# PEER down projection reorganised to put tokens on PSUM partitions, with evacuation through the row ring and a transpose back

A Trainium2 kernel in raw Bass, reviewed for correctness before it was run.

## The reference

~~~python
import jax, jax.numpy as jnp
from jax import lax
import numpy as np
D_MODEL = 1024
BATCH = 1
SEQ = 512
DEPTH = 2
CHUNK = 64
N_MIXERS = 2
N_A_LAYERS = (DEPTH + 1) // 2
N_B_LAYERS = DEPTH // 2
RMS_EPS = 1e-6
A_HEADS = 16
A_HEAD_DIM = D_MODEL // A_HEADS
A_KV_RANK = D_MODEL // 4
A_IDX_HEADS = 8
A_IDX_DIM = 64
A_TOPK_MAX = 256
A_QBLOCK = 128
A_SPLITS = [A_HEADS * A_HEAD_DIM,
            A_HEADS * A_HEAD_DIM + A_KV_RANK,
            A_HEADS * A_HEAD_DIM + A_KV_RANK + A_IDX_HEADS * A_IDX_DIM,
            A_HEADS * A_HEAD_DIM + A_KV_RANK + A_IDX_HEADS * A_IDX_DIM + A_IDX_DIM]
A_IN_COLS = A_SPLITS[-1] + A_IDX_HEADS
B_K_HEADS = 8
B_V_HEADS = 16
B_HEAD_DIM = 128
B_CONV = 4
B_KEY_WIDTH = B_K_HEADS * B_HEAD_DIM
B_VAL_WIDTH = B_V_HEADS * B_HEAD_DIM
B_CONV_WIDTH = 2 * B_KEY_WIDTH + B_VAL_WIDTH
B_IN_COLS = B_CONV_WIDTH + B_VAL_WIDTH + 2 * B_V_HEADS
P_HEADS = 8
P_N_KEYS = 128
P_N_EXPERTS = P_N_KEYS * P_N_KEYS
P_QUERY_DIM = 256
P_HALF = P_QUERY_DIM // 2
P_TOPK = 16
P_TOKEN_BLOCK = 128
kernel_name = "hybrid_dsa_gdn_peer_adaln"
def rms_norm(x, gain=None):
    xf = x.astype(jnp.float32)
    y = xf * lax.rsqrt(jnp.mean(xf * xf, axis=-1, keepdims=True) + RMS_EPS)
    if gain is not None:
        y = y * gain.astype(jnp.float32)
    return y.astype(x.dtype)
def l2_norm(x):
    xf = x.astype(jnp.float32)
    return xf * lax.rsqrt(jnp.sum(xf * xf, axis=-1, keepdims=True) + RMS_EPS)
def modulate(h, shift, scale):
    return h * (1.0 + scale[:, None, :]) + shift[:, None, :]
def dsa_mixer(h, w_in, kv_norm, w_uk, w_uv, w_out):
    b, t, _ = h.shape
    proj = h @ w_in
    q, c_kv, q_idx, k_idx, w_idx = jnp.split(proj, A_SPLITS, axis=-1)
    q = q.reshape(b, t, A_HEADS, A_HEAD_DIM)
    c_kv = rms_norm(c_kv, kv_norm)
    q_lat = jnp.einsum('bthd,rhd->bthr', q, w_uk) * (A_HEAD_DIM ** -0.5)
    q_idx = q_idx.reshape(b, t, A_IDX_HEADS, A_IDX_DIM)
    w_idx = w_idx * ((A_IDX_HEADS ** -0.5) * (A_IDX_DIM ** -0.5))
    n_sel = min(A_TOPK_MAX, t // 4)
    key_chunk = jnp.arange(t) // CHUNK
    def block(i):
        start = i * A_QBLOCK
        qi = lax.dynamic_slice_in_dim(q_idx, start, A_QBLOCK, axis=1)
        wi = lax.dynamic_slice_in_dim(w_idx, start, A_QBLOCK, axis=1)
        ql = lax.dynamic_slice_in_dim(q_lat, start, A_QBLOCK, axis=1)
        q_chunk = (start + jnp.arange(A_QBLOCK)) // CHUNK
        admissible = key_chunk[None, :] <= q_chunk[:, None]
        raw = jax.nn.relu(jnp.einsum('bqhd,bsd->bqhs', qi, k_idx))
        score = jnp.einsum('bqh,bqhs->bqs', wi, raw).astype(jnp.float32)
        score = jnp.where(admissible[None], score, -jnp.inf)
        top_val, top_idx = lax.top_k(score, n_sel)
        valid = jnp.isfinite(top_val)
        c_sel = jax.vmap(lambda cb, ib: cb[ib])(c_kv, top_idx)
        logits = jnp.einsum('bqhr,bqkr->bqhk', ql, c_sel).astype(jnp.float32)
        logits = jnp.where(valid[:, :, None, :], logits, -jnp.inf)
        p = jax.nn.softmax(logits, axis=-1).astype(h.dtype)
        o_lat = jnp.einsum('bqhk,bqkr->bqhr', p, c_sel)
        return jnp.einsum('bqhr,rhd->bqhd', o_lat, w_uv)
    out = lax.map(block, jnp.arange(t // A_QBLOCK))
    out = out.transpose(1, 0, 2, 3, 4).reshape(b, t, A_HEADS * A_HEAD_DIM)
    return out @ w_out
def chunk_gated_delta_rule(q, k, v, g, beta):
    b, t, nh, dk = q.shape
    dv = v.shape[-1]
    n = t // CHUNK
    f32 = jnp.float32
    def to_chunks(a):
        return a.astype(f32).reshape(b, n, CHUNK, nh, -1).transpose(0, 3, 1, 2, 4)
    def to_chunks_s(a):
        return a.astype(f32).reshape(b, n, CHUNK, nh).transpose(0, 3, 1, 2)
    q = to_chunks(q) * (dk ** -0.5)
    k = to_chunks(k)
    v = to_chunks(v)
    beta = to_chunks_s(beta)
    g = jnp.cumsum(to_chunks_s(g), axis=-1)
    tril = jnp.tril(jnp.ones((CHUNK, CHUNK), bool))
    strict = jnp.tril(jnp.ones((CHUNK, CHUNK), bool), -1)
    decay = jnp.exp(jnp.where(tril, g[..., :, None] - g[..., None, :], -jnp.inf))
    k_beta = k * beta[..., None]
    a_low = jnp.where(strict, jnp.einsum('bhncd,bhnsd->bhncs', k_beta, k) * decay, 0.0)
    lhs = a_low + jnp.eye(CHUNK, dtype=f32)
    rhs = jnp.concatenate([v * beta[..., None], k_beta * jnp.exp(g)[..., None]], axis=-1)
    sol = lax.linalg.triangular_solve(lhs, rhs, left_side=True, lower=True, unit_diagonal=True)
    u, w = sol[..., :dv], sol[..., dv:]
    attn = jnp.where(tril, jnp.einsum('bhncd,bhnsd->bhncs', q, k) * decay, 0.0)
    def step(state, inp):
        q_i, k_i, u_i, w_i, g_i, a_i = inp
        v_new = u_i - jnp.einsum('bhcd,bhde->bhce', w_i, state)
        o = jnp.einsum('bhcd,bhde->bhce', q_i * jnp.exp(g_i)[..., None], state) + \
            jnp.einsum('bhcs,bhse->bhce', a_i, v_new)
        g_last = g_i[..., -1]
        state = state * jnp.exp(g_last)[..., None, None] + jnp.einsum(
            'bhcd,bhce->bhde', k_i * jnp.exp(g_last[..., None] - g_i)[..., None], v_new)
        return state, o
    xs = tuple(jnp.moveaxis(a, 2, 0) for a in (q, k, u, w, g, attn))
    state0 = jnp.zeros((b, nh, dk, dv), f32)
    _, o = lax.scan(step, state0, xs)
    return o.transpose(1, 0, 3, 2, 4).reshape(b, t, nh, dv)
def gated_deltanet_mixer(h, w_in, conv_w, a_log, dt_bias, out_norm, w_out):
    b, t, _ = h.shape
    proj = h @ w_in
    qkv, z, beta_raw, a_raw = jnp.split(
        proj, [B_CONV_WIDTH, B_CONV_WIDTH + B_VAL_WIDTH, B_CONV_WIDTH + B_VAL_WIDTH + B_V_HEADS], axis=-1)
    qkv = lax.conv_general_dilated(qkv, conv_w.astype(qkv.dtype), window_strides=(1,),
                                   padding=[(B_CONV - 1, 0)],
                                   dimension_numbers=('NWC', 'WIO', 'NWC'),
                                   feature_group_count=B_CONV_WIDTH)
    qkv = jax.nn.silu(qkv)
    q, k, v = jnp.split(qkv, [B_KEY_WIDTH, 2 * B_KEY_WIDTH], axis=-1)
    rep = B_V_HEADS // B_K_HEADS
    q = jnp.repeat(l2_norm(q.reshape(b, t, B_K_HEADS, B_HEAD_DIM)), rep, axis=2)
    k = jnp.repeat(l2_norm(k.reshape(b, t, B_K_HEADS, B_HEAD_DIM)), rep, axis=2)
    v = v.reshape(b, t, B_V_HEADS, B_HEAD_DIM)
    beta = jax.nn.sigmoid(beta_raw.astype(jnp.float32))
    g = -jnp.exp(a_log.astype(jnp.float32)) * jax.nn.softplus(
        a_raw.astype(jnp.float32) + dt_bias.astype(jnp.float32))
    o = chunk_gated_delta_rule(q, k, v, g, beta)
    z = z.reshape(b, t, B_V_HEADS, B_HEAD_DIM).astype(jnp.float32)
    o = rms_norm(o, out_norm) * jax.nn.silu(z)
    return o.reshape(b, t, B_VAL_WIDTH).astype(h.dtype) @ w_out
def peer_ffn(h, w_q, sub_keys, u_tab, v_tab):
    b, t, d = h.shape
    n_tok = b * t
    x = h.reshape(n_tok, d)
    q = (x @ w_q).reshape(n_tok, P_HEADS, 2, P_HALF)
    s = jnp.einsum('nhpc,hpkc->nhpk', q, sub_keys).astype(jnp.float32)
    v1, i1 = lax.top_k(s[:, :, 0], P_TOPK)
    v2, i2 = lax.top_k(s[:, :, 1], P_TOPK)
    cand = (v1[..., :, None] + v2[..., None, :]).reshape(n_tok, P_HEADS, P_TOPK * P_TOPK)
    cand_idx = (i1[..., :, None] * P_N_KEYS + i2[..., None, :]).reshape(n_tok, P_HEADS, P_TOPK * P_TOPK)
    top_s, pos = lax.top_k(cand, P_TOPK)
    expert = jnp.take_along_axis(cand_idx, pos, axis=-1)
    gate = jax.nn.softmax(top_s, axis=-1).astype(h.dtype)
    n_blk = n_tok // P_TOKEN_BLOCK
    def blk(args):
        xb, eb, gb = args
        u = jnp.take(u_tab, eb, axis=0)
        act = jax.nn.gelu(jnp.einsum('td,thkd->thk', xb, u), approximate=False)
        vv = jnp.take(v_tab, eb, axis=0)
        return jnp.einsum('thk,thkd->td', gb * act, vv)
    y = lax.map(blk, (x.reshape(n_blk, P_TOKEN_BLOCK, d),
                      expert.reshape(n_blk, P_TOKEN_BLOCK, P_HEADS, P_TOPK),
                      gate.reshape(n_blk, P_TOKEN_BLOCK, P_HEADS, P_TOPK)))
    return y.reshape(b, t, d)
def setup_inputs(seed: int = 0) -> dict:
    key = jax.random.key(seed)
    ks = jax.random.split(key, 20)
    nrm = jax.random.normal
    D = D_MODEL
    dt = jnp.exp(jax.random.uniform(ks[10], (N_B_LAYERS, B_V_HEADS),
                                    minval=float(np.log(1e-3)), maxval=float(np.log(0.1))))
    return {
        "x": nrm(ks[0], (BATCH, SEQ, D), jnp.float32),
        "c": nrm(ks[1], (BATCH, D), jnp.float32),
        "a_w_in": nrm(ks[2], (N_A_LAYERS, D, A_IN_COLS)) * D ** -0.5,
        "a_kv_norm": 1.0 + 0.02 * nrm(ks[3], (N_A_LAYERS, A_KV_RANK)),
        "a_w_uk": nrm(ks[4], (N_A_LAYERS, A_KV_RANK, A_HEADS, A_HEAD_DIM)) * A_KV_RANK ** -0.5,
        "a_w_uv": nrm(ks[5], (N_A_LAYERS, A_KV_RANK, A_HEADS, A_HEAD_DIM)) * A_KV_RANK ** -0.5,
        "a_w_out": nrm(ks[6], (N_A_LAYERS, A_HEADS * A_HEAD_DIM, D)) * (A_HEADS * A_HEAD_DIM) ** -0.5,
        "b_w_in": nrm(ks[7], (N_B_LAYERS, D, B_IN_COLS)) * D ** -0.5,
        "b_conv": nrm(ks[8], (N_B_LAYERS, B_CONV, 1, B_CONV_WIDTH)) * B_CONV ** -0.5,
        "b_a_log": jnp.log(jax.random.uniform(ks[9], (N_B_LAYERS, B_V_HEADS), minval=1.0, maxval=16.0)),
        "b_dt_bias": dt + jnp.log(-jnp.expm1(-dt)),
        "b_out_norm": 1.0 + 0.02 * nrm(ks[11], (N_B_LAYERS, B_HEAD_DIM)),
        "b_w_out": nrm(ks[12], (N_B_LAYERS, B_VAL_WIDTH, D)) * B_VAL_WIDTH ** -0.5,
        "p_w_q": nrm(ks[13], (DEPTH, D, P_HEADS * P_QUERY_DIM)) * D ** -0.5,
        "p_sub_keys": nrm(ks[14], (DEPTH, P_HEADS, 2, P_N_KEYS, P_HALF)) * P_HALF ** -0.5,
        "p_u": nrm(ks[15], (DEPTH, P_N_EXPERTS, D)) * D ** -0.5,
        "p_v": nrm(ks[16], (DEPTH, P_N_EXPERTS, D)),
        "ada_w": nrm(ks[17], (DEPTH, D, 6 * D)) * (0.5 * D ** -0.5),
        "ada_b": 0.02 * nrm(ks[18], (DEPTH, 6 * D)),
        "final_norm": 1.0 + 0.02 * nrm(ks[19], (D,)),
    }
def reference(x, c, a_w_in, a_kv_norm, a_w_uk, a_w_uv, a_w_out, b_w_in, b_conv, b_a_log,
              b_dt_bias, b_out_norm, b_w_out, p_w_q, p_sub_keys, p_u, p_v, ada_w, ada_b,
              final_norm):
    cond = jax.nn.silu(c)
    for layer in range(DEPTH):
        mod = cond @ ada_w[layer] + ada_b[layer]
        sh_m, sc_m, g_m, sh_f, sc_f, g_f = jnp.split(mod, 6, axis=-1)
        h = modulate(rms_norm(x), sh_m, sc_m)
        j = layer // N_MIXERS
        if layer % N_MIXERS == 0:
            mix = dsa_mixer(h, a_w_in[j], a_kv_norm[j], a_w_uk[j], a_w_uv[j], a_w_out[j])
        else:
            mix = gated_deltanet_mixer(h, b_w_in[j], b_conv[j], b_a_log[j], b_dt_bias[j],
                                       b_out_norm[j], b_w_out[j])
        x = x + g_m[:, None, :] * mix
        h = modulate(rms_norm(x), sh_f, sc_f)
        x = x + g_f[:, None, :] * peer_ffn(h, p_w_q[layer], p_sub_keys[layer], p_u[layer], p_v[layer])
    return rms_norm(x, final_norm)
_drawn_inputs = setup_inputs
def setup_inputs(seed=0):
    import zlib
    import numpy as np
    out = dict(_drawn_inputs(seed))
    spreads = {}
    factors = {'a_kv_norm': 3.215, 'b_out_norm': 4.607, 'final_norm': 2.833}
    for name, (base, spread) in spreads.items():
        noise = np.random.default_rng([zlib.crc32(name.encode()), seed]).standard_normal(out[name].shape)
        drawn = base * np.exp(spread * noise) if base else spread * noise
        out[name] = __import__('jax').numpy.asarray(drawn.astype(out[name].dtype))
    for name, factor in factors.items():
        out[name] = (out[name] * factor).astype(out[name].dtype)
    return out
~~~

## The kernel before

This version passed the check below.

Parts that the change does not touch are left out, as marked.

~~~python
import math
from contextlib import ExitStack, contextmanager
import concourse.bass as bass
from concourse import mybir
from concourse.alu_op_type import AluOpType as ALU
F32 = mybir.dt.float32
F32R = mybir.dt.float32r
BF16 = mybir.dt.bfloat16
U32 = mybir.dt.uint32
I32 = mybir.dt.int32
ACT = mybir.ActivationFunctionType
AX = mybir.AxisListType
ds = bass.ds
P = 128
T = 512
TT = T // P
D = 1024
KD = D // P
EPS = 1e-6
CHUNK = 64
HEADS, HD, RANK = 16, 64, 256
IH, ID = 8, 64
NARROW = 32
SEL = min(256, T // 4)
PAIR_STEPS = HEADS // 2 * TT
LAG = 3
HALF = T // 2
LATE = 2 * D // T
HALVES = 4 * D // HALF
C_Q, C_KV, C_QI, C_KI = 0, HEADS * HD, HEADS * HD + RANK, HEADS * HD + RANK + IH * ID
C_WI = C_KI + ID
NEG, TAKEN = -1.0e30, -3.0e38
KH, VH, BD = 8, 16, 128
PAIRS = VH // 2
STEPS = VH // 4 * TT
SOLVES = 7
C_BETA = 2 * KH * BD + 2 * VH * BD
HB = 32
PH, NK, TOPK = 8, 128, 16
PM = 2 * PH
ROWS = [TOPK // (a + 1) for a in range(TOPK)]
NC_ = sum(ROWS)
OFF = [sum(ROWS[:a]) for a in range(TOPK)]
FOURS = range(4, TOPK + 1, 4)
AMONG = [sum(n // (a + 1) for a in range(n)) for n in FOURS]
GB = 64
GQ = NK // 4
U_LAST = 8
TD = T - P
SLOTS = PH * TOPK
RING = 4
U_AHEAD = NK - U_LAST - 4 * (TD // 32)
ROWS_EARLY, ROWS_STEP = 32, 8
UNHELPED, HELPED, ALONE = 3, 8, 5
ROWS_LATE = SLOTS - ROWS_EARLY - ROWS_STEP * (TD // 32)
FREE_AT_START = {"attn_raw": 1, "pack_ready": 1, "amat_ready": 1, "w_ready": 1}
# ... lines 57 to 60 left out
SH_M, SC_M, G_M, SH_F, SC_F, G_F = (KD * n for n in range(6))
# ... lines 62 to 81 left out
class Tally:
    def __init__(self, eng):
        self.eng, self.n, self.loops = eng, {}, []
    def now(self, key):
        v = self.n.get(key, 0)
        for i, per in self.loops:
# ... lines 88 to 105 left out
def hybrid_trunk(nc, x_t, c_t, ada_w, ada_b, a_w_in, a_kv_norm, a_w_uk, a_w_uv, a_w_out, b_w_in, b_conv,
# ... lines 107 to 109 left out
    def sem(name):
        if name not in sems:
            sems[name] = ctx.enter_context(nc.semaphore(name))
        return sems[name]
    def sb(name, shape, dt=F32, where=None):
        return (where or ctx).enter_context(nc.sbuf_tensor(name, shape, dt))
    def dram(name, shape, dt=F32):
        return nc.dram_tensor(name, shape, dt).ap()
    with ctx:
        bank = [ctx.enter_context(nc.psum_tensor(f"bank{b}", [P, T], F32)) for b in range(8)]
# ... lines 120 to 199 left out
        V = sb("V", [P, TT, PM, TOPK], where=stage_)
        I = sb("I", [P, TT, PM, TOPK], where=stage_)
# ... lines 202 to 207 left out
        posf = sb("posf", [P, PH, TOPK], where=stage_)
        eq = [sb(f"eq{q}", [P, PH, 4, n], where=stage_) for q, n in enumerate(AMONG)]
        TS = sb("TS", [P, TT, PH, TOPK], where=stage_)
        E = sb("E", [P, TT, PH, TOPK], where=stage_)
        Ei = sb("Ei", [P, 2, TT * P], I32, where=stage_)
        Ef = V[:, :, :, :].rearrange("p (n t) m k -> p n (t m k)", n=2)
        tsum = sb("tsum", [P, TT * PH], where=stage_)
        iotac = sb("iotac", [P, NC_], where=stage_)
        iotac_i = sb("iotac_i", [P, NC_], I32, where=stage_)
        stage_.close()
        stage_ = ExitStack()
        gst = sb("gst", [P, 2, NK, GB], where=stage_)
        oh = sb("oh", [P, 2, 2, 4, P], where=stage_)
        stage_.close()
        stage_ = ExitStack()
        gg = sb("gg", [P, 2, TD // GB, 4, GB], where=stage_)
        ua = sb("ua", [P, 4, TD], where=stage_)
        W = sb("W", [P, 4, 2, TD], F32R, where=stage_)
        wp = sb("wp", [P, 2, TD], where=stage_)
        stage_.close()
        part.close()
        g_dram = dram("g_scratch", [TD // GB, P, NK, GB])
        act_dram = dram("act_scratch", [NK, P, TD])
        def raw(s):
            if s < 2:
                return w_ring[:, s, :, :]
            return hT[:, 2 * s - 4:2 * s - 2, :].rearrange("p a (b c) -> p (a b) c", c=P)
        def ga(s):
            return hT[:, 4 + s, 0:TD]
        part = ExitStack()
        us = sb("us", [P, 2, 4, TT, P], where=part)
        tri = sb("tri", [P, P], where=part)
        strict = sb("strict", [P, P], where=part)
        decay_last = sb("decay_last", [P, TT, VH], where=part)
        onorm = sb("onorm", [P, 1], where=part)
        w_beta = sb("w_beta", [P, KD, 2 * VH], where=part)
        stage_ = ExitStack()
        hw = sb("hw", [P, 4, 2, KD, P], F32R, where=stage_)
        stage_.close()
        OT = sb("OT", [P, VH, T], where=part)
        solve_ = ExitStack()
        gstat = sb("gstat", [P, 6, TT, VH], where=solve_)
        graw, gcum, eg, ekd, beta, bege = (gstat[:, n, :, :] for n in range(6))
        gtmp = sb("gtmp", [P, 3, TT, VH], where=solve_)
        alog = sb("alog", [P, VH], where=solve_)
        dtb = sb("dtb", [P, VH], where=solve_)
        convw = sb("convw", [P, 2 * KH + VH, 4], where=solve_)
        cy = sb("cy", [P, 2, 4, T], where=solve_)
        sq = sb("sq", [P, 2, T], where=solve_)
        rn = sb("rn", [P, 2, T], where=solve_)
        gsel = sb("gsel", [P, TT, 2], where=solve_)
        BS = sb("BS", [P, 2, TT, P], where=solve_)
        eD = sb("eD", [P, 2, TT, P], where=solve_)
        eDT = sb("eDT", [P, 2, TT, P], where=solve_)
        eG = sb("eG", [P, 2, T], where=solve_)
# ... lines 263 to 267 left out
        SA = sb("SA", [P, 2, HB, HB], where=solve_)
        X = sb("X", [P, 2, HB, HB], where=solve_)
# ... lines 270 to 288 left out
        S = sb("S", [P, 2, 4, P], where=solve_)
# ... lines 290 to 321 left out
        def _(pe):
# ... lines 323 to 335 left out
            def narrow_rows(b, w):
# ... lines 337 to 341 left out
                mm.then_inc(psum_full[b], 1)
            def narrow_columns(b, rows, width):
                take(b)
                for tt in range(TT):
# ... lines 346 to 398 left out
            def attention():
                mark("attn")
                t.turn("h_ready", KD)
                def in_tile(i, b, by_block=False, between=None):
                    s = i % 2
                    pe.wait_ge(sem(f"split_done{s}"), t.turn(f"split{s}") + 2)
                    take(b)
                    for k in range(KD):
# ... lines 407 to 503 left out
                def outputs(hp):
# ... lines 505 to 513 left out
                    mm.then_inc(psum_full[b], 1)
                def out_tile(m, first=0, last=KD):
                    s = m % 2
                    if first == 0:
                        pe.wait_ge(sem(f"split_done{s}"), t.turn(f"split{s}") + 2)
                        take(s)
                    for k in range(first, last):
# ... lines 521 to 565 left out
            def peer(l):
                mark(f"router{l}")
                t.turn("h_ready", KD)
                def turn_input(k):
# ... lines 570 to 573 left out
                    if k % 4 == 3:
                        mm.then_inc(psum_full[6 + k // 4], 1)
                def split_product(s, c=P, by_block=False):
                    pe.wait_ge(sem(f"split_done{s}"), t.turn(f"split{s}") + 2)
                    take(s)
                    for k in range(KD):
# ... lines 580 to 586 left out
                def scores(s):
                    pe.wait_ge(psum_free[s], t.now(s))
                    pe.wait_ge(sem(f"keys_loaded{s % 2}"), t.turn(f"keys{s % 2}") * 16 + 16)
                    take(4 + s % 2)
# ... lines 591 to 608 left out
                for s in range(4):
                    split_product(s)
                pe.wait_ge(sem("choices_ready"), l + 1)
                for n, src in enumerate((TS[:, :, :, :].rearrange("p t h k -> p (t h k)"), Ef[:, 0, :], Ef[:, 1, :])):
                    take(4 + n)
                    for tt in range(1, TT):
                        mm = nc.tensor.transpose(bank[4 + n][:, tt * P:(tt + 1) * P], src[:, tt * P:(tt + 1) * P], ident[:, :])
                    mm.then_inc(psum_full[4 + n], 1)
                mark(f"gates{l}")
                def dense_gates(a):
                    pe.wait_ge(sem("oh2_ready"), t.turn("oh2") + 1)
                    take(6 + a)
                    for j in range(4):
                        mm = nc.tensor.matmul(bank[6 + a][:, j * NK:(j + 1) * NK], oh[:, a, 0, j, :], oh[:, a, 1, j, :],
                                              start=True, stop=True)
                    mm.then_inc(psum_full[6 + a], 1)
                with t.loop(TD // 32, {6: 4, 7: 4, "oh2": 8} | each_slot(4)):
                    for s in range(4):
                        split_product(s)
                        dense_gates(0)
                        dense_gates(1)
                for n in range(U_LAST):
                    split_product(n % 4)
                mark(f"down{l}")
                for s in range(4):
                    pe.wait_ge(psum_full[s], t.now(s))
                    pe.sem_inc(sem(f"down_used{s}"), 1)
                def down(s, first=False, last=False):
                    pe.wait_ge(sem(f"split_done{s}"), t.turn(f"split{s}") + 2)
                    pe.wait_ge(sem("w_ready"), t.turn("w_tile") + 2)
                    for j in range(KD):
                        if first:
                            take(j)
                        hi, lo = hl[:, s, 0, j, :], hl[:, s, 1, j, :]
                        nc.tensor.matmul(bank[j][:, P:], hi, W[:, s, 0, :], start=first, stop=False)
                        nc.tensor.matmul(bank[j][:, P:], hi, W[:, s, 1, :], start=False, stop=False)
                        mm = nc.tensor.matmul(bank[j][:, P:], lo, W[:, s, 0, :], start=False, stop=last)
                    if not last:
                        mm.then_inc(sem(f"down_used{s}"), 1)
                for s in range(4):
                    down(s, first=(s == 0))
                with t.loop(NK // 4 - 2, {"w_tile": 4, "split0": 1, "split1": 1, "split2": 1, "split3": 1}):
                    for s in range(4):
                        down(s)
                for s in range(4):
                    down(s, last=(s == 3))
                pe.wait_ge(sem("rows_stage"), 3 * l + 3)
                for j in range(KD):
                    nc.tensor.transpose(bank[j][:, 0:P], xtok[:, j * P:(j + 1) * P], ident[:, :]).then_inc(psum_full[j], 1)
            def deltanet():
                mark("gdn")
                mark("gdn_heads")
                for b in (2, 7, 7):
                    marks["gdn_heads"][b] += 1
                def head_tile(n):
                    s, b = n % 4, n % 2
                    pe.wait_ge(sem(f"split_done{s}"), t.turn(f"split{s}") + 2)
                    take(b)
                    high, low = head_weights(n)
                    for k in range(KD):
                        if n == 0:
                            pe.wait_ge(sem("hx_ready"), 2 * KD + k + 1)
                        nc.tensor.matmul(bank[b][:, :], high[:, k, :], hxg[:, 0, k, :], start=(k == 0), stop=False)
                        nc.tensor.matmul(bank[b][:, :], high[:, k, :], hxg[:, 1, k, :], start=False, stop=False)
                        mm = nc.tensor.matmul(bank[b][:, :], low[:, k, :], hxg[:, 0, k, :], start=False, stop=(k == KD - 1))
                    mm.then_inc(psum_full[b], 1)
                head_tile(0)
                pe.wait_ge(sem("gdn_params"), 80)
                narrow_rows(7, w_beta[:, :, :])
                narrow_columns(7, sq[:, 0, :], 2 * VH)
                head_tile(1)
                pe.wait_ge(sem("gdn_from_dve"), 2)
                pe.wait_ge(sem("gdn_masks"), 3)
                g_all = graw.rearrange("p t h -> p (t h)")
                n = TT * VH
                take(2)
                nc.tensor.matmul(bank[2][:, 0:n], tri[:, :], g_all, start=True, stop=True)
                nc.tensor.matmul(bank[2][:, n:2 * n], ones[:, :], g_all, start=True, stop=True).then_inc(psum_full[2], 1)
                def lengths(i):
                    for q in range(2):
# ... lines 689 to 773 left out
                def solve_between(n, i):
                    if n < STEPS - TT:
                        solve(*solve_at(n, i))
                def four(b, left, right, first=True, last=True):
                    for a in range(4):
                        mm = nc.tensor.matmul(bank[b][:, a * P:(a + 1) * P], left(a), right(a),
# ... lines 780 to 792 left out
                for n in range(STEPS):
# ... lines 794 to 802 left out
                    else:
                        pe.wait_ge(psum_free[1], t.now(1))
                        take(0)
                        four(0, lambda a: wTs[:, g % 2, a, c], lambda a: S[:, n % 2, a, :])
# ... lines 807 to 811 left out
                    solve_between(n, 1)
                    pe.wait_ge(psum_free[0], t.now(0))
                    if tt < TT - 1:
                        take(1)
# ... lines 816 to 824 left out
                def out_half(m, s):
                    pe.wait_ge(sem(f"split_done{s}"), t.turn(f"split{s}") + 2)
                    if s == 0:
                        take(m % 2)
# ... lines 829 to 860 left out
        def _(sp):
# ... lines 862 to 889 left out
            def attention():
                def slot(s):
                    sp.wait_ge(sem(f"split_done{s}"), t.turn(f"raw{s}") + 1)
                    return w_ring[:, s, :, :]
                def load_in(i, m0):
# ... lines 895 to 1358 left out
        def _(act):
# ... lines 1360 to 1382 left out
            def norm(stage, gain=None, l=0, sh=0, sc=0, split=None, x_block=None, prelude=None):
# ... lines 1384 to 1394 left out
                def high_of_input(k):
                    act.wait_ge(sem("act_step"), t.turn("act_step") + 1)
                    nc.scalar.activation(split[:, 0, k, :], hT[:, k, :], ACT.Copy).then_inc(sem("hx_high"), 1)
                for k in range(KD):
                    act.wait_ge(sem("hn_ready"), t.turn("hn") + 1)
# ... lines 1400 to 1413 left out
                return high
            def evac(b, dst, src=None, func=ACT.Copy):
                full(b)
                nc.scalar.activation(dst, bank[b][:, :] if src is None else src, func).then_inc(psum_free[b], 1)
            def attention():
# ... lines 1419 to 1422 left out
                in_high(3)
                act.wait_ge(psum_free[0], t.now(0))
                act.wait_ge(psum_free[1], t.now(1))
                nc.scalar.activation(ckv_sq[:, :, :], ckvT[:, :, :], ACT.Square).then_inc(sem("mixer_squares"), 1)
                full(0)
                nc.scalar.activation(kidxT[:, :], bank[0][:, :], ACT.Copy).then_inc(sem("idx_ready"), 1)
                act.wait_ge(sem("idx_ready"), 1)
                act.sem_inc(psum_free[0], 1)
# ... lines 1431 to 1440 left out
                for m in range(4):
                    b = m % 2
                    full(b)
                    nc.scalar.activation(qidxT[:, m, :], bank[b][:, :], ACT.Copy).then_inc(sem("idx_ready"), 1)
                    act.wait_ge(sem("idx_ready"), 3 + m)
                    act.sem_inc(psum_free[b], 1)
                    in_high(5 + m)
                for m in range(KD):
                    for n in range(IH * m, IH * (m + 1) if m < TT else 0):
                        N = (m + 1) * P
# ... lines 1451 to 1463 left out
                sync("heads")
                act.wait_ge(psum_free[0], t.now(0))
                act.wait_ge(psum_free[1], t.now(1))
                act.wait_ge(psum_free[5], t.now(5))
                act.wait_ge(psum_free[6], t.now(6))
                act.wait_ge(psum_free[7], t.now(7))
                act.sem_inc(sem("qkv_ready"), 1)
                def exponentials(m):
                    tt = m % TT
                    N = (tt + 1) * P
# ... lines 1474 to 1486 left out
                def out_high(m):
                    s = m % 2
                    act.wait_ge(sem(f"raw_loaded{s}"), t.turn(f"raw{s}") * 16 + 16)
                    if m >= 2:
                        act.wait_ge(psum_full[s], marks["attn_out"][s] + m // 2)
                    nc.scalar.activation(aw[:, s, 0, :, :], w_ring[:, s, :, :], ACT.Copy).then_inc(sem(f"high_done{s}"), 1)
                for m in range(PAIR_STEPS + LAG + 1):
                    if m < PAIR_STEPS:
# ... lines 1495 to 1497 left out
                    if m >= TT + LAG and (m - LAG) % TT == 0:
                        hp = (m - LAG) // TT - 1
                        full(6)
                        nc.scalar.activation(o_hi[:, hp, :], bank[6][:, :], ACT.Copy).then_inc(sem("ao_high"), 1)
                    if m < HALVES:
                        evac(7, half_part[:, :], bank[7][:, 0:HALF])
# ... lines 1504 to 1507 left out
            def first_splits(l):
                sync(f"router{l}")
                used0 = {s: marks[f"router{l}"].get(s, 0) - t.n.get(f"raw{s}", 0) for s in range(4)}
                def high(s, used=None):
# ... lines 1512 to 1515 left out
                    else:
                        act.wait_ge(sem(f"down_used{s}"), t.turn(f"down{s}") + 1)
                    nc.scalar.activation(hl[:, s, 0, :, :], raw(s), ACT.Copy).then_inc(sem(f"high_done{s}"), 1)
                high(0)
                high(1)
                return high
            def peer(l, high):
# ... lines 1523 to 1526 left out
                if l == 0:
                    for c, b in enumerate(late_bank):
                        act.wait_ge(psum_full[b], marks["router0"][b])
                        nc.scalar.activation(rows[:, c, 0:T], bank[b][:, :], ACT.Copy).then_inc(psum_free[b], 1)
                for h in range(2):
                    evac(6 + h, xtok[:, h * T:(h + 1) * T])
# ... lines 1533 to 1542 left out
                def activations(s):
                    act.wait_ge(sem(f"act_stored{s}"), t.turn(f"out_{s}") * 16 + 16)
                    full(s)
                    nc.scalar.activation(ga(s), bank[s][:, P:], ACT.Gelu).then_inc(psum_free[s], 1)
                    act.wait_ge(psum_free[s], t.now(s))
                    act.sem_inc(sem(f"gelu_done{s}"), 1)
                per = {k: 1 for s in range(4) for k in (s, f"raw{s}", f"out_{s}")}
# ... lines 1550 to 1559 left out
                for n, dst in enumerate((gT[:, :], iT[:, 0, P:], iT[:, 1, P:])):
                    full(4 + n)
                    nc.scalar.activation(dst, bank[4 + n][:, P:], ACT.Copy).then_inc(sem("iT_ready"), 1)
                    act.wait_ge(sem("iT_ready"), 3 * l + n + 1)
                    act.sem_inc(psum_free[4 + n], 1)
# ... lines 1565 to 1574 left out
                with t.loop(TD // GB // 2, {k: v * 4 for k, v in per.items()} | {6: 16, 7: 16, "out0": 1, "out1": 1, "hot": 32}) as o:
                    for par in range(2):
# ... lines 1577 to 1585 left out
                        for a in range(2):
                            act.wait_ge(psum_free[6 + a], t.now(6 + a))
                        act.sem_inc(sem("gst_ready"), 1)
                for s in range(4):
                    base = l * (NK // 4 + (1 if s < 3 else 0))
                    t.n[f"w_high{s}"] = base
                    t.n[f"down{s}"] = base + (1 if s < 2 else 0)
                def w_high(s, first=False):
                    act.wait_ge(sem("gated"), t.turn("gated") + 1)
                    n = t.turn(f"w_high{s}")
                    if not first:
                        act.wait_ge(sem(f"down_used{s}"), n + 1)
                    nc.scalar.activation(W[:, s, 0, :], wp[:, s % 2, :], ACT.Copy).then_inc(sem("w_high"), 1)
                for n in range(U_LAST):
                    high((n + 2) % 4)
                    if n == U_LAST - 2:
                        act.wait_ge(sem("rows_stage"), 3 * l + 2)
                        nc.scalar.activation(dots[:, :], dots[:, :], ACT.Gelu).then_inc(sem("exps"), 1)
                    if n == U_LAST - 1:
                        w_high(0, first=True)
                    activations(n % 4)
                for s in range(4):
                    if s > 0:
                        w_high(s, first=True)
                    high((s + 2) % 4, used="down")
                per = {f"{name}{s}": 1 for name in ("raw", "down", "w_high") for s in range(4)}
                with t.loop(NK // 4 - 2, per | {"gated": 4}):
                    for s in range(4):
                        w_high(s)
                        high((s + 2) % 4, used="down")
                for s in range(4):
                    w_high(s)
                    if s < 2:
                        high((s + 2) % 4, used="down")
            def head_high(n):
                s = n % 4
                act.wait_ge(sem(f"raw_loaded{s}"), t.turn(f"raw{s}") * 16 + 16)
                if n >= 4:
                    act.wait_ge(psum_full[n % 2], marks["gdn"][n % 2] + (n - 4) // 2 + 1)
                nc.scalar.activation(head_weights(n)[0], w_ring[:, n % 2, :, :], ACT.Copy).then_inc(sem(f"high_done{s}"), 1)
            def first_heads():
                head_high(0)
                head_high(1)
            def deltanet():
                sync("gdn")
                head_high(2)
                evac(7, sq[:, 0, :])
                act.wait_ge(sem("gdn_params"), 80)
                full(7)
                ba = bank[7][:, 0:TT * 2 * VH].rearrange("p (t c) -> p t c", c=2 * VH)
                step(nc.scalar.activation(beta, ba[:, :, 0:VH], ACT.Sigmoid))
                step(nc.scalar.activation(alog[:, :], alog[:, :], ACT.Exp))
                act.sem_inc(sem("gdn_from_act"), 1)
                act.wait_ge(sem("gdn_from_dve"), 1)
                step(nc.scalar.activation(gtmp[:, 1, :, :], gtmp[:, 0, :, :], ACT.Abs))
                step(nc.scalar.activation(gtmp[:, 1, :, :], gtmp[:, 1, :, :], ACT.Exp, scale=-1.0))
                nc.scalar.activation(gtmp[:, 1, :, :], gtmp[:, 1, :, :], ACT.Ln, bias=1.0).then_inc(sem("gdn_from_act"), 1)
                act.wait_ge(sem("gdn_from_dve"), 3)
                nc.scalar.activation(eg, gcum, ACT.Exp)
                nc.scalar.activation(ekd, gtmp[:, 2, :, :], ACT.Exp)
                nc.scalar.activation(decay_last[:, :, :], gtmp[:, 1, :, :], ACT.Exp).then_inc(sem("gdn_from_act"), 1)
                act.wait_ge(sem("gdn_from_dve"), 4)
# ... lines 1648 to 1666 left out
                def roots(i):
                    for q, per in ((0, 3), (1, 2)):
                        act.wait_ge(psum_full[5 + q], marks["gdn_heads"].get(5 + q, 0) + per * i + 1)
                        nc.scalar.activation(rn[:, q, :], bank[5 + q][:, :], ACT.Sqrt, bias=eps[:, 0:1]
                                             ).then_inc(psum_free[5 + q], 1)
# ... lines 1672 to 1687 left out
                def keys_by_token():
                    full(4)
                    nc.scalar.activation(ktok[:, :, :].rearrange("p t c -> p (t c)"), bank[4][:, :], ACT.Copy
                                         ).then_inc(psum_free[4], 1)
                    act.wait_ge(psum_free[4], t.now(4))
                    act.sem_inc(sem("ktok_ready"), 1)
                def gate_out(n):
# ... lines 1695 to 1751 left out
                def weight_high(m, s):
# ... lines 1753 to 1755 left out
                    elif m > 0:
                        act.wait_ge(psum_full[(m - 1) % 2], after[(m - 1) % 2] + (m - 1) // 2 + 1)
                    nc.scalar.activation(gw[s][:, 0, :, :], w_ring[:, s, :, :], ACT.Copy).then_inc(sem(f"high_done{s}"), 1)
                def output_high(g, first=0, last=TT):
                    act.wait_ge(psum_free[4], base[4] + TT * g + last)
                    c = slice(first * P, last * P)
                    nc.scalar.activation(ohl(g)[:, 0, :, c], OT[:, 4 * g:4 * g + 4, c], ACT.Copy).then_inc(sem("o_high"), 1)
                for n in range(STEPS):
                    solve_between(n, 0)
# ... lines 1765 to 1802 left out
        def _(dve):
# ... lines 1804 to 1811 left out
            def carry():
                dve.sem_inc(sem("seen"), 1)
            def modulations(first, last, scales):
                full(3)
                dve.wait_ge(sem("small_loaded"), 48)
                flat = mods[:, :, :].rearrange("p l c -> p (l c)")
                nc.vector.tensor_tensor(flat[:, first:last], bank[3][:, first:last],
                                        adab[:, :, :].rearrange("p l c -> p (l c)")[:, first:last], ALU.add
                                        ).then_inc(psum_free[3], 1)
                dve.wait_ge(psum_free[3], t.now(3))
                for c in scales:
                    ins = nc.vector.tensor_scalar(flat[:, c:c + KD], flat[:, c:c + KD], 1.0, None, ALU.add)
# ... lines 1824 to 1842 left out
            def attention():
# ... lines 1844 to 1851 left out
                for n in range(TT * IH):
                    tt, h = n // IH, n % IH
                    N = (tt + 1) * P
# ... lines 1855 to 1876 left out
                for tt in range(1, TT):
                    N = (tt + 1) * P
# ... lines 1879 to 1883 left out
                def maxima(m):
                    tt, s = m % TT, 2 * (m % 4)
                    N = (tt + 1) * P
# ... lines 1887 to 1896 left out
                def normalise(m):
                    tt, s = m % TT, 2 * (m % 4)
                    N = (tt + 1) * P
# ... lines 1900 to 1926 left out
                for m in range(KD):
# ... lines 1928 to 1931 left out
                    if m + 2 < KD:
                        dve.wait_ge(sem(f"high_done{s}"), marks["attn_out"][f"split{s}"] + m // 2 + 2)
                        nc.vector.tensor_tensor(aw[:, s, 1, :, :], w_ring[:, s, :, :], aw[:, s, 0, :, :].bitcast(F32),
                                                ALU.subtract).then_inc(sem(f"split_done{s}"), 1)
            def x_updated():
                for b in range(8):
                    if t.n.get(b, 0):
                        dve.wait_ge(psum_free[b], t.now(b))
                dve.sem_inc(sem("x_ready"), 1)
            def peer(l):
                sync(f"router{l}")
                if l == 0:
                    dve.wait_ge(psum_full[6], marks["router0"].get(6, 0) + 2)
                    nc.vector.tensor_tensor(mods[:, 1, 0:G_M], bank[6][:, 0:G_M], mods[:, 1, 0:G_M], ALU.add
                                            ).then_inc(psum_free[6], 1)
# ... lines 1947 to 1983 left out
                def low_half(s, turn):
                    dve.wait_ge(sem(f"high_done{s}"), turn + 1)
                    nc.vector.tensor_tensor(hl[:, s, 1, :, :], raw(s), hl[:, s, 0, :, :].bitcast(F32), ALU.subtract
                                            ).then_inc(sem(f"split_done{s}"), 1)
                def low_ahead(s, four):
                    low_half(s, four + (t.n.get(f"split{s}", 0) + PM // 4))
# ... lines 1990 to 2068 left out
                def dotted():
                    dve.wait_ge(sem("row_used"), t.now("row"))
                for j in range(ROWS_EARLY):
                    dot(j % RING, dots[:, j:j + 1])
# ... lines 2073 to 2110 left out
                def gate(s, par):
                    dve.wait_ge(sem(f"act_loaded{s}"), t.turn(f"act{s}") * 16 + 16)
                    dve.wait_ge(sem("w_ready"), t.now("gated") + 1)
                    nc.vector.tensor_tensor(wp[:, s % 2, :].rearrange("p (b t) -> p b t", t=GB),
                                            ua[:, s, :].rearrange("p (b t) -> p b t", t=GB), gg[:, par, :, s, :],
                                            ALU.mult).then_inc(sem("gated"), 1)
                    dve.wait_ge(sem("gated"), t.turn("gated") + 1)
                    dve.sem_inc(sem(f"act_used{s}"), 1)
                def w_low(s):
                    dve.wait_ge(sem("w_high"), t.turn("w_high") + 1)
                    nc.vector.tensor_tensor(W[:, s, 1, :], wp[:, s % 2, :], W[:, s, 0, :].bitcast(F32), ALU.subtract
                                            ).then_inc(sem("w_ready"), 1)
                def add_row(r, column):
                    dotted()
                    dve.wait_ge(sem(f"row_loaded{r}"), t.turn(f"row{r}") * 16 + 16)
                    nc.vector.scalar_tensor_tensor(xtok[:, :], rows[:, r, :], column, xtok[:, :], ALU.mult, ALU.add
                                                   ).then_inc(sem("row_used"), 1)
                    t.turn("row")
                per = {f"{name}{s}": 2 for name in ("split", "act") for s in range(4)} | {f"row{r}": 2 for r in range(RING)} | {"row": 8}
                with t.loop(NK // 8, per | {"gg0": 1, "gg1": 1, "gated": 8, "w_high": 8}) as i:
                    for par in range(2):
                        dve.wait_ge(sem(f"gg_loaded{par}"), t.turn(f"gg{par}") * 16 + 16)
                        for s in range(4):
                            gate(s, par)
                            if s == 3:
                                dve.sem_inc(sem(f"gg_used{par}"), 1)
                            low(s)
                            w_low(s)
                            add_row(s, gtok[:, ds(i * 8 + (4 * par + s), 1)])
                dotted()
                dve.sem_inc(sem("rows_stage"), 1)
                for j in range(KD):
                    full(j)
                    nc.vector.scalar_tensor_tensor(xT[:, j, :], bank[j][:, :], mods[:, l, G_F + j:G_F + j + 1], xT[:, j, :],
                                                   ALU.mult, ALU.add).then_inc(psum_free[j], 1)
            def deltanet():
                sync("gdn")
                dve.wait_ge(sem("gdn_params"), 80)
                t.turn(7)
                full(7)
                dve.wait_ge(sem("gdn_from_act"), 1)
                ba = bank[7][:, 0:TT * 2 * VH].rearrange("p (t c) -> p t c", c=2 * VH)
                rows = [P, TT, VH]
                nc.vector.tensor_tensor(gtmp[:, 0, :, :], ba[:, :, VH:2 * VH], dtb[:, :].unsqueeze(1).to_broadcast(rows),
                                        ALU.add).then_inc(psum_free[7], 1)
                dve.wait_ge(psum_free[7], t.now(7))
                dve.sem_inc(sem("gdn_from_dve"), 1)
                step(nc.vector.tensor_scalar(gtmp[:, 2, :, :], gtmp[:, 0, :, :], 0.0, None, ALU.max))
                dve.wait_ge(sem("gdn_from_act"), 2)
                step(nc.vector.tensor_tensor(gtmp[:, 1, :, :], gtmp[:, 1, :, :], gtmp[:, 2, :, :], ALU.add))
                nc.vector.scalar_tensor_tensor(graw, gtmp[:, 1, :, :], -1.0, alog[:, :].unsqueeze(1).to_broadcast(rows),
                                               ALU.mult, ALU.mult).then_inc(sem("gdn_from_dve"), 1)
                full(2)
                n = TT * VH
                step(nc.vector.tensor_copy(gcum.rearrange("p t h -> p (t h)"), bank[2][:, 0:n]))
                step(nc.vector.tensor_copy(gtmp[:, 1, :, :].rearrange("p t h -> p (t h)"), bank[2][:, n:2 * n]))
                nc.vector.tensor_tensor(gtmp[:, 2, :, :], gtmp[:, 1, :, :], gcum, ALU.subtract).then_inc(psum_free[2], 1)
                dve.wait_ge(psum_free[2], t.now(2))
                dve.sem_inc(sem("gdn_from_dve"), 1)
                step(nc.vector.tensor_scalar(gtmp[:, 0, :, :], gcum, -1.0, None, ALU.mult))
# ... lines 2171 to 2185 left out
                def head_low(n):
# ... lines 2187 to 2189 left out
                    nc.vector.tensor_tensor(low, w_ring[:, n % 2, :, :], high.bitcast(F32), ALU.subtract
                                            ).then_inc(sem(f"split_done{s}"), 1)
                def normalise(i):
                    for q in range(2):
# ... lines 2194 to 2215 left out
                def values(i, a):
                    full(5)
                    nc.vector.tensor_tensor(pack[:, a, 0, :].rearrange("p (t c) -> p t c", c=P),
                                            bank[5][:, :].rearrange("p (t c) -> p t c", c=P),
                                            beta[:, :, 2 * i + a:2 * i + a + 1].to_broadcast([P, TT, P]), ALU.mult
                                            ).then_inc(psum_free[5], 1)
                    dve.wait_ge(psum_free[5], t.now(5))
                    dve.sem_inc(sem("pack_v"), 1)
                for i in range(KH + 1):
# ... lines 2225 to 2291 left out
                for n in range(STEPS):
# ... lines 2293 to 2300 left out
                    if tt < TT - 1:
                        full(1)
                        if tt > 0:
                            dve.wait_ge(psum_free[1], t.now(1) - 1)
                        for a in range(4):
                            to, added = S[:, (n + 1) % 2, a, :], bank[1][:, a * P:(a + 1) * P]
# ... lines 2307 to 2318 left out
                    for i in range(3, SOLVES):
                        solve_between(n, i)
                def last_low(first, last, nth):
                    c = slice(first * P, last * P)
                    dve.wait_ge(sem("o_high"), nth)
                    nc.vector.tensor_tensor(ohl(3)[:, 1, :, c], OT[:, 12:16, c], ohl(3)[:, 0, :, c].bitcast(F32), ALU.subtract
                                            ).then_inc(sem("o_low_last"), 1)
                def weight_low(m, s):
                    dve.wait_ge(sem(f"high_done{s}"), marks["gdn_out"].get(f"split{s}", 0) + m + 1)
                    nc.vector.tensor_tensor(gw[s][:, 1, :, :], w_ring[:, s, :, :], gw[s][:, 0, :, :].bitcast(F32),
                                            ALU.subtract).then_inc(sem(f"split_done{s}"), 1)
                last_low(0, TT - 1, 4)
                normalise(STEPS - 1)
# ... lines 2332 to 2386 left out
def kernel(**inputs):
# ... lines 2388 to 2393 left out
    args = [nc.dram_tensor(n, v.shape, mybir.dt.from_np(v.dtype), kind="ExternalInput").ap() for n, v in arrays.items()]
    out = nc.dram_tensor("out_t", (D, T), F32, kind="ExternalOutput").ap()
# ... lines 2396 to 2399 left out
~~~

## The change

The second PEER product now uses token blocks of `W` as the stationary operand and 512 columns of the value tile as the moving operand. It accumulates in six full banks instead of eight banks of 384 columns, so each value tile needs fewer and wider matmuls. The last two tiles are ordered by half, so the first three banks can be evacuated while the other three finish. ScalarE and VectorE share the copies into the now idle `rows` ring, and TensorE transposes these together with `xtok` for the unchanged residual update.

~~~diff
--- before.py
+++ after.py
@@ -231,8 +231,10 @@
         def raw(s):
             if s < 2:
                 return w_ring[:, s, :, :]
             return hT[:, 2 * s - 4:2 * s - 2, :].rearrange("p a (b c) -> p (a b) c", c=P)
+        def down_bank(tb, h):
+            return 4 * h + tb
         def ga(s):
             return hT[:, 4 + s, 0:TD]
         part = ExitStack()
         us = sb("us", [P, 2, 4, TT, P], where=part)
@@ -632,30 +634,45 @@
                 mark(f"down{l}")
                 for s in range(4):
                     pe.wait_ge(psum_full[s], t.now(s))
                     pe.sem_inc(sem(f"down_used{s}"), 1)
-                def down(s, first=False, last=False):
-                    pe.wait_ge(sem(f"split_done{s}"), t.turn(f"split{s}") + 2)
-                    pe.wait_ge(sem("w_ready"), t.turn("w_tile") + 2)
-                    for j in range(KD):
-                        if first:
-                            take(j)
-                        hi, lo = hl[:, s, 0, j, :], hl[:, s, 1, j, :]
-                        nc.tensor.matmul(bank[j][:, P:], hi, W[:, s, 0, :], start=first, stop=False)
-                        nc.tensor.matmul(bank[j][:, P:], hi, W[:, s, 1, :], start=False, stop=False)
-                        mm = nc.tensor.matmul(bank[j][:, P:], lo, W[:, s, 0, :], start=False, stop=last)
-                    if not last:
-                        mm.then_inc(sem(f"down_used{s}"), 1)
+                def down(s, first=False, halves=(0, 1), last=False):
+                    if 0 in halves:
+                        pe.wait_ge(sem(f"split_done{s}"), t.turn(f"split{s}") + 2)
+                        pe.wait_ge(sem("w_ready"), t.turn("w_tile") + 2)
+                    for tb in range(TT - 1):
+                        w_hi, w_lo = W[:, s, 0, tb * P:(tb + 1) * P], W[:, s, 1, tb * P:(tb + 1) * P]
+                        for h in halves:
+                            b = down_bank(tb, h)
+                            if first:
+                                take(b)
+                            p_hi, p_lo = (hl[:, s, n, 4 * h:4 * h + 4, :].rearrange("p a c -> p (a c)") for n in range(2))
+                            nc.tensor.matmul(bank[b][:, :], w_hi, p_hi, start=first, stop=False)
+                            nc.tensor.matmul(bank[b][:, :], w_hi, p_lo, start=False, stop=False)
+                            mm = nc.tensor.matmul(bank[b][:, :], w_lo, p_hi, start=False, stop=last)
+                            if last:
+                                mm.then_inc(psum_full[b], 1)
+                    return mm
                 for s in range(4):
-                    down(s, first=(s == 0))
+                    down(s, first=(s == 0)).then_inc(sem(f"down_used{s}"), 1)
                 with t.loop(NK // 4 - 2, {"w_tile": 4, "split0": 1, "split1": 1, "split2": 1, "split3": 1}):
                     for s in range(4):
-                        down(s)
-                for s in range(4):
-                    down(s, last=(s == 3))
+                        down(s).then_inc(sem(f"down_used{s}"), 1)
+                down(0)
+                down(1)
+                for h in range(2):
+                    down(2, halves=(h,))
+                    down(3, halves=(h,), last=True)
                 pe.wait_ge(sem("rows_stage"), 3 * l + 3)
-                for j in range(KD):
-                    nc.tensor.transpose(bank[j][:, 0:P], xtok[:, j * P:(j + 1) * P], ident[:, :]).then_inc(psum_full[j], 1)
+                for h in range(2):
+                    for tb in range(TT - 1):
+                        pe.wait_ge(psum_free[down_bank(tb, h)], t.now(down_bank(tb, h)))
+                    for j in range(4 * h, 4 * h + 4):
+                        take(j)
+                        c = slice(j * P, (j + 1) * P)
+                        for tb in range(TT - 1):
+                            nc.tensor.transpose(bank[j][:, (tb + 1) * P:(tb + 2) * P], rows[:, tb, c], ident[:, :])
+                        nc.tensor.transpose(bank[j][:, 0:P], xtok[:, c], ident[:, :]).then_inc(psum_full[j], 1)
             def deltanet():
                 mark("gdn")
                 mark("gdn_heads")
                 for b in (2, 7, 7):
@@ -1616,8 +1633,13 @@
                 for s in range(4):
                     w_high(s)
                     if s < 2:
                         high((s + 2) % 4, used="down")
+                act.wait_ge(sem("rows_stage"), 3 * l + 3)
+                for tb, h in ((0, 0), (2, 0), (1, 1)):
+                    b = down_bank(tb, h)
+                    act.wait_ge(psum_full[b], marks[f"down{l}"].get(b, 0) + 1)
+                    nc.scalar.activation(rows[:, tb, h * T:(h + 1) * T], bank[b][:, :], ACT.Copy).then_inc(psum_free[b], 1)
             def head_high(n):
                 s = n % 4
                 act.wait_ge(sem(f"raw_loaded{s}"), t.turn(f"raw{s}") * 16 + 16)
                 if n >= 4:
@@ -2138,8 +2160,15 @@
                             w_low(s)
                             add_row(s, gtok[:, ds(i * 8 + (4 * par + s), 1)])
                 dotted()
                 dve.sem_inc(sem("rows_stage"), 1)
+                for tb, h in ((0, 0), (1, 0), (2, 0), (0, 1), (1, 1), (2, 1)):
+                    b = down_bank(tb, h)
+                    if (tb + h) % 2:
+                        full(b)
+                        nc.vector.tensor_copy(rows[:, tb, h * T:(h + 1) * T], bank[b][:, :]).then_inc(psum_free[b], 1)
+                    else:
+                        t.turn(b)
                 for j in range(KD):
                     full(j)
                     nc.vector.scalar_tensor_tensor(xT[:, j, :], bank[j][:, :], mods[:, l, G_F + j:G_F + j + 1], xT[:, j, :],
                                                    ALU.mult, ALU.add).then_inc(psum_free[j], 1)
~~~

## The check

The check is the build for the chip, then a run in the instruction-level simulator with its race detector on. The run must end, and the outputs must be finite and agree with the reference within bounds. The ways it can end:

A. it passes
B. a data race: two accesses to the same memory (SBUF, PSUM or DRAM) that nothing orders, a PSUM bank conflict among them
C. a semaphore race: a wait that different increments can meet, or an increment or clear that is not ordered with a wait and can change what the wait sees
D. deadlock or hang: instructions wait on each other for ever, whether the build finds the cycle, the simulator stops, or the run times out
E. NaN or inf turns up in an output or on the way
F. wrong values: finite, but they differ from the reference by more than the check allows
G. a read of memory that was never written or still holds another tile's data, or an access out of bounds
H. the build refuses the kernel: no space, an operand or instruction that the hardware rules do not allow, or a check of the builder such as low-precision accumulation
I. the chip stops the program with an error

## The review, before the run

**Counts on `down_used{s}` (least trusted).** TensorE increments it and ScalarE waits on it in `w_high` and `high(..., used="down")`.

Before the change, one layer gave these increments:
- one from `pe.sem_inc(sem(f"down_used{s}"), 1)`;
- one from the first `down(s)`;
- `NK // 4 - 2` = 30 from the loop;
- one from the final four tiles, except s = 3, because of `if not last`.

That is 33 for s = 0, 1, 2 and 32 for s = 3. ScalarE's base for layer `l` is exactly this: `base = l * (NK // 4 + (1 if s < 3 else 0))`.

After the change, the final tiles are `down(0)`, `down(1)`, `down(2, halves=(h,))` and `down(3, halves=(h,), last=True)`. None of them carries `.then_inc(sem(f"down_used{s}"), 1)`. Every s now gets 1 + 1 + 30 = 32 per layer. The `base` line is not in the diff.

Layer 0 has base 0. The last `w_high(s)` has n = 31 and waits for 32, which the loop supplies. The last `high(2, used="down")` also waits for 32. The last `high(0, used="down")`, which starts from 1, reaches 32 in the loop. Layer 0 therefore ends normally as far as these lines show.

In layer 1, `t.n["down2"]` = 33.
- After the eight `U_LAST` tiles, ScalarE runs `high((s + 2) % 4, used="down")` with s = 0. It waits for `down_used2` >= 34.
- The semaphore holds 32 from layer 0 plus 1 from layer 1's `sem_inc`, so 33.
- The only further increment is layer 1's own `down(2)`. That waits on `split_done2`, which needs VectorE's `low_half`, which needs `high_done2` from the blocked ScalarE instruction.
- TensorE in fact stops earlier, in `down(1)`. `w_ready` needs `w_high(1, first=True)`, which stands behind the blocked `high(2)` in ScalarE's order.

Nothing breaks this cycle.

**PSUM turns.** TensorE takes banks 0, 1, 2, 4, 5, 6 twice and banks 3, 7 once. `psum_full` rises by the same numbers. VectorE calls `full(b)` or `t.turn(b)` once for each of the six, then `full(j)` for all eight, so its tally agrees. ScalarE uses `marks[f"down{l}"].get(b, 0) + 1`, which is the first of the two. `psum_free` gets one increment per use. Safe.

**Accumulation.** Each bank starts with one `start=True` matmul covering 128 partitions and 512 columns, so no group clears another's bits. One output fills exactly one 2 KiB bank. Safe.

**Order of the half tiles.** Waits on `split_done` and `w_ready` are taken only when `0 in halves`, so each tile consumes one turn. The `halves=(1,)` calls read data already waited for. Safe.

**`rows` ring.** VectorE has passed `dotted()` before it writes. ScalarE waits on `rows_stage` at `3 * l + 3`, which VectorE raises after `dotted()`. The loop consumes 16 × 8 = 128 rows. The copies are disjoint: (0,0), (2,0), (1,1) on ScalarE and the other three on VectorE. TensorE waits for all three `psum_free` of a half before it transposes. Safe in the visible lines.

The lifetime of `rows` now extends to the transposes. Whether an early load for the DeltaNet part shares its bytes cannot be seen. `xtok` was already read that late, which makes such an overlap less likely to matter.

**Bank conflicts.** Half 0 is evacuated from banks 0 to 2 while half 1 accumulates in 4 to 6. Transposes write bank `j` only after `take(j)`. Safe.

**Tail waits.** TensorE signals all six banks before it waits on `rows_stage`. For their copies, ScalarE and VectorE wait only on those signals, and ScalarE also on `rows_stage`, which VectorE raises before its own copies. No cycle here.

**Layout and dtypes.** `W[token block]` transposed times `hl[4h:4h+4]` gives tokens by 512 features. The transposed block lands at columns `(tb + 1) * P`, the token range the old code wrote as `P:`. Both matmul operands keep the split formats used before, and the three hi/lo products are unchanged. Numerics are equivalent.

Chances: A 3%, B 3%, C 1%, D 89%, E 0.5%, F 1%, G 1%, H 1%, I 0.5%.

Forecast: D.

## The result

The version deadlocked.

~~~text
DeadlockException: Deadlock detected!
simulate(): machine quiescent with 43 timeline(s) still parked — deadlock:
  core 0 I-11763: parked on SemWait { wait: SyncWait { sync_type: semaphore, id: 229, ant_name: Some("row_used"), wait_mode: sem_ge_imm, wait_value: Some(386), wait_reg: None }, receive_overhead_ns: 8 }
  core 0 I-16716: parked on SemWait { wait: SyncWait { sync_type: semaphore, id: 143, ant_name: Some("down_used2"), wait_mode: sem_ge_imm, wait_value: Some(34), wait_reg: None }, receive_overhead_ns: 8 }
  core 0 I-16718: parked on DeviceAcquire { device: Engine { engine: Activation, component: WAIT_STAGE }, role: OTHER, parts: DeviceParts { mask: 65535, mode: 0 } }
  core 0 I-16720: parked on DeviceAcquire { device: Engine { engine: Activation, component: WAIT_STAGE }, role: OTHER, parts: DeviceParts { mask: 65535, mode: 0 } }
  core 0 I-20586: parked on SemWait { wait: SyncWait { sync_type: semaphore, id: 245, ant_name: Some("w_high"), wait_mode: sem_ge_reg, wait_value: None, wait_reg: Some("DVE_tmp_20575") }, receive_overhead_ns: 7 }
  core 0 I-20588: parked on DeviceAcquire { device: Engine { engine: DVE, component: WAIT_STAGE }, role: OTHER, parts: DeviceParts { mask: 65535, mode: 0 } }
  core 0 I-21004: parked on SemWait { wait: SyncWait { sync_type: semaphore, id: 201, ant_name: Some("act_used2"), wait_mode: sem_ge_reg, wait_value: None, wait_reg: Some("SP_tmp_9478") }, receive_overhead_ns: 0 }
  core 0 I-6901: parked on DeviceAcquire { device: Engine { engine: PE, component: WAIT_STAGE }, role: OTHER, parts: DeviceParts { mask: 65535, mode: 0 } }
  core 0 I-6901: parked on SemWait { wait: SyncWait { sync_type: semaphore, id: 145, ant_name: Some("w_ready"), wait_mode: sem_ge_imm, wait_value: Some(131), wait_reg: None }, receive_overhead_ns: 29 }
  core 0 I-6902: parked on DeviceAcquire { device: Engine { engine: PE, component: WAIT_STAGE }, role: OTHER, parts: DeviceParts { mask: 65535, mode: 0 } }
  core 0 I-6903: parked on DeviceAcquire { device: Engine { engine: PE, component: WAIT_STAGE }, role: OTHER, parts: DeviceParts { mask: 65535, mode: 0 } }
  core 0 I-6904: parked on DeviceAcquire { device: Engine { engine: PE, component: WAIT_STAGE }, role: OTHER, parts: DeviceParts { mask: 65535, mode: 0 } }
  core 0 I-6905: parked on DeviceAcquire { device: Engine { engine: PE, component: WAIT_STAGE }, role: OTHER, parts: DeviceParts { mask: 65535, mode: 0 } }
  core 0 I-6906: parked on DeviceAcquire { device: Engine { engine: PE, component: WAIT_STAGE }, role: OTHER, parts: DeviceParts { mask: 65535, mode: 0 } }
[cut]
~~~

## The repair

A later version passed the same check. Against the failing version:

~~~diff
--- before.py
+++ after.py
@@ -651,22 +651,24 @@
                             mm = nc.tensor.matmul(bank[b][:, :], w_lo, p_hi, start=False, stop=last)
                             if last:
                                 mm.then_inc(psum_full[b], 1)
                     return mm
                 for s in range(4):
                     down(s, first=(s == 0)).then_inc(sem(f"down_used{s}"), 1)
                 with t.loop(NK // 4 - 2, {"w_tile": 4, "split0": 1, "split1": 1, "split2": 1, "split3": 1}):
                     for s in range(4):
                         down(s).then_inc(sem(f"down_used{s}"), 1)
-                down(0)
-                down(1)
+                for s in range(2):
+                    down(s).then_inc(sem(f"down_used{s}"), 1)
                 for h in range(2):
-                    down(2, halves=(h,))
+                    mm = down(2, halves=(h,))
+                    if h == 1:
+                        mm.then_inc(sem("down_used2"), 1)
                     down(3, halves=(h,), last=True)
                 pe.wait_ge(sem("rows_stage"), 3 * l + 3)
                 for h in range(2):
                     for tb in range(TT - 1):
                         pe.wait_ge(psum_free[down_bank(tb, h)], t.now(down_bank(tb, h)))
                     for j in range(4 * h, 4 * h + 4):
                         take(j)
                         c = slice(j * P, (j + 1) * P)
                         for tb in range(TT - 1):
~~~

## Why

The fault is a semaphore tally kept on two engines and changed on only one. ScalarE starts each layer's `down_used{s}` count from a fixed number, `base = l * (NK // 4 + (1 if s < 3 else 0))`. With `NK // 4` = 32, that is 33 increments per layer for s = 0, 1, 2 and 32 for s = 3.

The old TensorE code met this number. It gave 1 from `pe.sem_inc(sem(f"down_used{s}"), 1)`, 1 from the first four tiles, 30 from the loop, and 1 from the last four under `if not last`, which left out s = 3.

The change moves the increment out of `down` to the call sites. The first four tiles and the loop have it. The tail calls `down(0)`, `down(1)` and `down(2, halves=(h,))` do not, so every s gets 32 per layer.

Layer 0 does not notice. Its base is 0, and the highest wait of `w_high(s)` or `high(..., used="down")` is 32, which the loop supplies.

In layer 1, the code order of each engine is this:

- **ScalarE** runs the `U_LAST` tiles, which include `w_high(0, first=True)`. Then comes `high(2, used="down")`, and behind it `w_high(1, first=True)`. `t.n["down2"]` is 33, so `high(2)` waits for 34.
- **TensorE** gives its one `sem_inc` before any `down`, so the semaphore stands at 32 + 1 = 33. The next increment belongs to layer 1's `down(2)`, after `down(0)` and `down(1)`.
- **VectorE** finishes `w_low(0)` and later reaches `w_low(1)`, which needs `w_high(1)`.

So ScalarE waits for `down(2)`. TensorE stops before that, in `down(1)`, for `w_ready` from `w_low(1)`. VectorE waits for `w_high(1)`, which stands behind ScalarE's wait. Even without that path, `down(2)` needs `split_done2`. That needs `high_done2`, which the blocked `high(2)` itself would signal.

The message fits. I-16716 is parked on `down_used2` at 34. Layer 0 never asks for more than 32, and layer 1's waiting `w_high(2)` calls begin at 35, so 34 is the first `high(2, used="down")` of layer 1.

I-6901 is parked on `w_ready` at 131. With 128 tiles in layer 0, tile 1 of layer 1 has index 129 and waits for 129 + 2. I-20586 is a VectorE wait on `w_high`. I-16718 and I-16720 queue behind the ScalarE wait. The parked `row_used` and `act_used2` waits fit a stopped VectorE, but parts of their counting are left out.

The repair puts the three increments back. `down(0)` and `down(1)` get them in the `for s in range(2)` loop. For s = 2, the increment goes on the last matmul of the second half, after both halves of `hl[:, 2]` have been read. The totals are 33, 33, 33 and 32 again, as `base` states.

Only the s = 2 increment meets the reported wait. Without those for s = 0 and 1, later layer-1 waits would be one short in the same way: the first `high(0, used="down")` of layer 1, just before the loop, would want 35 with 34 present, for example. With `base` as it stands, all three are therefore needed. This is a cure, since each wait is again matched with the matmul it was written for. No other line differs, so the bank order, the evacuation into `rows` and the transposes played no part.

Setting `base` to `l * (NK // 4)` for every s would also balance the visible counts (not run). Whether a left-out line also waits on `down_used` is not shown.

## On a chip

A chip should hang in the same place, because the wait for 34 can never be met by the instruction streams themselves; the Trainium skill's page "Debugging Trainium Hangs" lists an unsatisfiable set of semaphore waits as a cause of kernel hangs. This rests on that page and on the counts in the code; no chip run is shown.

## The review in hindsight

The review named the fault and chose the right letter. The deciding step was to add up `down_used{s}` per layer on TensorE before and after the change, then set both totals against the unchanged ScalarE line: "Every s now gets 1 + 1 + 30 = 32 per layer. The `base` line is not in the diff."

It also carried the count into layer 1. Layer 0 alone balances at 32 and would have looked sound. The forecast wait of 34 is the tool's `down_used2` wait value; the 33 present is not printed by the tool and rests on the count. The statement that TensorE stops earlier, in `down(1)`, agrees with the parked `w_ready` wait at 131. No real flaw shows in the steps that led to the forecast.

## What to carry to other kernels

When a change moves a semaphore increment from inside a helper to its call sites, list every old call that gave one, including those under a condition such as `if not last`, and compare totals per semaphore index. Then find where the waiting engine keeps its own count of the same semaphore, above all a hard-coded base per layer. Trace the second layer or repetition with numbers: here the first one ended normally with one increment missing for each of s = 0, 1 and 2, and the shortage only blocked in the next.
